# A change to a kernel

A Trainium2 kernel in raw Bass. Each change is traced through the code before it is run; then its result is given, and at the end why.

## The inputs

From the reference program:

~~~python
D_MODEL = 1024
BATCH = 1
SEQ = 1024
DEPTH = 1
CTX_LEN = 256
GRID_W = 64
D_MIX = D_MODEL
RET_HEADS = 4
RET_DK = 64
RET_DV = 128
D_RET_QK = RET_HEADS * RET_DK
D_RET_V = RET_HEADS * RET_DV
FOURIER_GROUPS = 4
FOURIER_CH = 128
D_FOURIER = FOURIER_GROUPS * FOURIER_CH
D_IN = 2 * D_RET_QK + 3 * D_RET_V + D_FOURIER
D_FF = 2816
RET_CHUNK = 128
ROPE_BASE = 10000.0
N_MOD = 9
EPS = 1e-6
kernel_name = "hybrid_retention_fourier_macaron_dit_block"
_drawn_inputs = setup_inputs
def setup_inputs(seed: int = 0) -> dict:
    key = jax.random.key(seed)
    ks = jax.random.split(key, 18)
    f32 = jnp.float32
    nrm = lambda k, shape, s: (jax.random.normal(k, shape, f32) * s)
    gain = lambda k, shape: 1.0 + 0.02 * jax.random.normal(k, shape, f32)
    base_decay = jnp.log(1.0 - 2.0 ** (-5.0 - jnp.arange(RET_HEADS, dtype=f32)))
    ret_log_decay = base_decay[None, None, :] * (1.0 + 0.05 * jax.random.normal(ks[11], (DEPTH, 2, RET_HEADS), f32))
    return {
        "x": nrm(ks[0], (BATCH, SEQ, D_MODEL), 1.0),
        "c": nrm(ks[1], (BATCH, D_MODEL), 1.0),
        "ctx": nrm(ks[2], (BATCH, CTX_LEN, D_MODEL), 1.0),
        "c_ctx": nrm(ks[3], (D_MODEL,), 1.0),
        "w_mod": nrm(ks[4], (DEPTH, D_MODEL, N_MOD * D_MODEL), 0.5 * D_MODEL ** -0.5),
        "b_mod": nrm(ks[5], (DEPTH, N_MOD * D_MODEL), 0.02),
        "norm_ffn1": gain(ks[6], (DEPTH, D_MODEL)),
        "w13_ffn1": nrm(ks[7], (DEPTH, D_MODEL, 2 * D_FF), D_MODEL ** -0.5),
        "w2_ffn1": nrm(ks[8], (DEPTH, D_FF, D_MODEL), D_FF ** -0.5),
        "norm_mix": gain(ks[9], (DEPTH, D_MODEL)),
        "w_in": nrm(ks[10], (DEPTH, D_MODEL, D_IN), D_MODEL ** -0.5),
        "ret_log_decay": ret_log_decay,
        "w_out": nrm(ks[12], (DEPTH, D_MIX, D_MODEL), D_MIX ** -0.5),
        "norm_ffn2": gain(ks[13], (DEPTH, D_MODEL)),
        "w13_ffn2": nrm(ks[14], (DEPTH, D_MODEL, 2 * D_FF), D_MODEL ** -0.5),
        "w2_ffn2": nrm(ks[15], (DEPTH, D_FF, D_MODEL), D_FF ** -0.5),
        "norm_final": gain(ks[16], (D_MODEL,)),
    }
def setup_inputs(seed=0):
    import zlib
    import numpy as np
    out = dict(_drawn_inputs(seed))
    spreads = {}
    factors = {'norm_ffn1': 8.0, 'norm_mix': 32.967, 'norm_ffn2': 22.326, 'norm_final': 8.366}
    for name, (base, spread) in spreads.items():
        noise = np.random.default_rng([zlib.crc32(name.encode()), seed]).standard_normal(out[name].shape)
        drawn = base * np.exp(spread * noise) if base else spread * noise
        out[name] = __import__('jax').numpy.asarray(drawn.astype(out[name].dtype))
    for name, factor in factors.items():
        out[name] = (out[name] * factor).astype(out[name].dtype)
    return out
~~~

## The kernel

This version passes the check below. Parts that the changes do not touch are left out, as marked.

~~~python
from contextlib import ExitStack
import numpy as np
import concourse.bass as bass
from concourse import mybir
from concourse.alu_op_type import AluOpType as ALU
F32 = mybir.dt.float32
F32R = mybir.dt.float32r
ACT = mybir.ActivationFunctionType
P = 128
D = 1024
KT = D // P
SEQ, CTX = 1024, 256
# ... lines 13 to 16 left out
NMOD = 9
H, DK, DV = 4, 64, 128
FG, FC = 4, 128
CH = 128
NCH, NCC = SEQ // CH, CTX // CH
EPS = 1e-6
SLOTS = 3
UNIT = 1024
HALF = 512
NQ = SEQ // 4
UP_UNITS = 6
U_FFN1 = 0
U_MIX = U_FFN1 + UP_UNITS * GROUPS
MIX_GROUPS = (("fu", 4), ("kc", 0), ("vc", 1), ("qk", 0), ("v", 1), ("gf", 2), ("gb", 3))
U_DFT = U_MIX + 4 * len(MIX_GROUPS)
U_OUT = U_DFT + 4
# ... lines 33 to 38 stand in the diff
class Ffn:
    def __init__(self, tag, u0, chunks, gate, with_mods):
        self.tag, self.u0, self.chunks, self.gate, self.with_mods = tag, u0, chunks, gate, with_mods
        self.C = len(chunks)
        self.spans = ((0, 3, 2), (3, NMOD - 2, 1), (NMOD - 2, GROUPS - 1, 0)) if with_mods else ((0, GROUPS - 1, 0),)
class Norm:
    def __init__(self, tag, chunks, shift, scale, gain):
# ... lines 46 to 48 left out
        self.at = {x: n for n, x in enumerate(tiles)}
# ... lines 50 to 69 left out
ALL = LAT + ((1024, 256, 1),)
def slab_offset(nc, slab):
    return nc.lookup_mloc(slab.name).addr
def build(nc, t):
# ... lines 74 to 80 stand in the diff
                                           offset=base + 4 * offset)
        o = 0
        h_lat = place("h_lat", 0, o, shape=[KT, SEQ]); o += KT * SEQ
        O_HCTX = o
        h_ctx = place("h_ctx", 0, o, shape=[KT, CTX]); o += KT * CTX
# ... lines 86 to 91 stand in the diff
        O_R = o
        g_hi = place("g_hi", 0, o, F32R, [2, TOK]); o += 2 * TOK
        g_lo = place("g_lo", 0, o, F32R, [2, TOK]); o += 2 * TOK
        O_SCR = o
        silu_a = [place(f"silu_a{c}", 0, o + at, shape=[HALF // (1 + (c == 2))]) for c, at in enumerate((0, 512, 2048))]
        prod = [place(f"prod{c}", 0, o + at, shape=[HALF // (1 + (c == 2))]) for c, at in enumerate((1024, 1536, 2304))]
        mod_acc_ctx = place("mod_acc_ctx", 0, o + 2560, shape=[D]); o += 3584
        O_MS = o
        mod_stage = place("mod_stage", 0, o, shape=[2, UNIT]); o += 2 * UNIT
        def small(name, *shape):
            nonlocal o
            words = int(np.prod(shape))
# ... lines 104 to 110 stand in the diff
        atmp = small("atmp", KT, 2)
        ghalf = small("ghalf", 2, KT, 2)
        lg = small("lg", 2, H)
        pvec = small("pvec", 2)
        zeta = small("zeta", 2, H)
        dcs = small("dcs", H)
        stats = small("stats", 2 * H, 6)
        mv = small("mv", 2 * H, 2)
        rs = small("rs", 2 * H)
# ... lines 120 to 130 stand in the diff
        ab_out = place("ab_out", 0, O_R, shape=[4, UNIT])
        kc = place("kc", 0, O_R + 4096, shape=[NCC, H * DK])
        v = place("v", 0, O_R + 4608, shape=[NCH + NCC, HALF])
        ut = place("ut", 0, O_R + 4608, shape=[FG, SEQ])
        gbuf_a = place("gbuf_a", 0, O_R + 9728, shape=[2, HALF])
        gbuf_b = place("gbuf_b", 0, O_HCTX, shape=[4, HALF])
        q = O_X
        ret_hi = place("ret_hi", 0, q, F32R, [H, SEQ]); q += H * SEQ
        ret_lo = place("ret_lo", 0, q, F32R, [H, SEQ]); q += H * SEQ
# ... lines 140 to 147 left out
        kz = place("kz", 0, q, shape=[2, H, P]); q += 2048
        gin = place("gin", 0, q, shape=[2, 2, HALF]); q += 2048
        assert q <= O_X + 2 * KT * TOK
        qT = place("qT", 0, O_HCTX, shape=[H, CH])
# ... lines 152 to 168 stand in the diff
        stage_in = [sem(f"stage_in{i}") for i in range(SLOTS)]
        hi_done, lo_done, mix_unit = sem("hi_done"), sem("lo_done"), sem("mix_unit")
        mod_in = [sem(f"mod_in{i}") for i in range(2)]
        mod_mm, mod_ready = sem("mod_mm"), sem("mod_ready")
        gate_ready = sem("gate_ready")
        mod_chain = sem("mod_chain")
        ctx_in, x_in, small_in, cond_ready, ones_set = (sem(n) for n in ("ctx_in", "x_in", "small_in", "cond_ready", "ones_set"))
        pre_in = [sem(f"pre_in{i}") for i in range(4)]
        rope_in = sem("rope_in")
        dve_step, act_prep = sem("dve_step"), sem("act_prep")
        FFN = [Ffn("1", U_FFN1, ALL, 0, True), Ffn("2", U_FFN2, LAT, 1, False)]
        for f in FFN:
            f.up_done, f.silu_done, f.mult_done, f.ghi_done, f.glo_done, f.down_done, f.acc_done = (
                sem(n + f.tag) for n in ("up_done", "silu_done", "mult_done", "ghi_done", "glo_done", "down_done", "acc_done"))
        O_G = O_R
        SPOTS = {"a": ((O_G, O_G + 512), (O_G + 1024, O_G + 1536, O_G + 2048), (O_G + 2304, O_G + 2816, O_G + 3328)),
                 "m": ((O_SCR + 2560, O_SCR + 3072), (O_MS, O_MS + 512, O_MS + 1024), (O_MS + 1280, O_ROPE, O_ROPE + 512)),
                 "b": ((O_HCTX, O_HCTX + 512), (O_MS, O_MS + 512), (O_MS + 1024, O_HCTX + 1024, O_HCTX + 1536)),
                 "f": ((O_HCTX, O_HCTX + 512), (O_MS, O_MS + 512), (O_MS + 1024, O_HCTX + 1024, O_HCTX + 1536))}
        NORM = {}
        for tag, chunks, shift, scale, gain in (("a", ALL, 0, 1, 0), ("m", ALL, 3, 4, 1), ("b", LAT, 6, 7, 2), ("f", LAT, None, None, 3)):
            n = Norm(tag, chunks, shift, scale, gain)
            squares, sums, scaled = SPOTS[tag]
            n.square = [place(f"square{j}_{tag}", 0, at, shape=[HALF]) for j, at in enumerate(squares)]
            n.total = [place(f"total{c}_{tag}", 0, at, shape=[chunks[c][1]]) for c, at in enumerate(sums)]
            n.scaled = [place(f"scaled{j}_{tag}", 0, at, shape=[HALF]) for j, at in enumerate(scaled)]
            n.sq, n.add, n.stat, n.var, n.root, n.rec, n.t, n.hi, n.lo = (
                sem(s + "_" + tag) for s in ("n_sq", "n_add", "n_stat", "n_var", "n_root", "n_rec", "n_t", "n_hi", "n_lo"))
            NORM[tag] = n
        mix_mm, mix_act, mix_dve = sem("mix_mm"), sem("mix_act"), sem("mix_dve")
        ab_spill = [sem(f"ab_spill{i}") for i in range(4)]
        gate_spill = [sem(f"gate_spill{i}") for i in range(6)]
        rope_done = sem("rope_done")
        mask_in, dm_exp, dm_done = sem("mask_in"), sem("dm_exp"), sem("dm_done")
        kz_done, u_mm, u_ev, rec_done = sem("kz_done"), sem("u_mm"), sem("u_ev"), sem("rec_done")
        qq_done, t_mm, t_act, t_dve = sem("qq_done"), sem("t_mm"), sem("t_act"), sem("t_dve")
        s_mm, p_done, o_mm, var_done, root_done, rs_done = (sem(n) for n in ("s_mm", "p_done", "o_mm", "var_done", "root_done", "rs_done"))
# ... lines 206 to 213 stand in the diff
        def h_of(m, chunk):
            start, n, which = chunk
            return h_ctx[:, m, :] if which else h_lat[:, m, start:start + n]
        outs = []
        for name, _ in MIX_GROUPS:
            if name == "fu":
                outs += [("fu", n, (n,), "ad"[n % 2 == 0]) for n in range(8)]
            elif name == "kc":
                outs += [("kc", n, (n,), "a") for n in range(NCC)]
            elif name == "vc":
# ... lines 224 to 230 left out
        for n, (kind, i, banks, who) in enumerate(outs):
            counts[who] += 1
            before = [last_in_bank[b] for b in banks if b in last_in_bank]
            order[kind, i] = (n + 1, who, counts[who], before)
# ... lines 235 to 240 stand in the diff
            pe.matmul(out, wl, xh, start=start, stop=False)
            pe.matmul(out, wh, xl, start=False, stop=False)
            return pe.matmul(out, wh, xh, start=False, stop=stop)
        @block.sync
        def _(sp):
            def unit(u, src, more=0):
                s = u % SLOTS
                sp.wait_ge(lo_done, more + (u - SLOTS + 1 + LO_BIAS))
                sp.dma_start(stage[:, s, :], src).then_inc(stage_in[s], 16)
            sp.dma_start(cond[:, :, :], t["cond"]).then_inc(small_in, 16)
            sp.dma_start(b_mod[:, :], t["b_mod"]).then_inc(small_in, 16)
            sp.dma_start(gains[:, :, :], t["gains"]).then_inc(small_in, 16)
            for dst, name in ((ident[:, :], "ident"), (chan[:, :], "chan"), (pvec[:, :], "pvec")):
                sp.dma_start(dst, t[name]).then_inc(small_in, 16)
            sp.dma_start(lg[:, :, :], t["lg"]).then_inc(small_in, 16)
            for m in range(0, KT, 2):
                sp.dma_start(h_lat[:, m:m + 2, :], t["x"][m:m + 2].rearrange("m p c -> p m c")).then_inc(x_in, 16)
            sp.dma_start(h_ctx[:, :, :], t["ctx"].rearrange("m p c -> p m c")).then_inc(ctx_in, 16)
# ... lines 259 to 261 left out
            def mod_row(group, k):
                sp.wait_ge(mod_chain, KT * group + (k + 1))
                sp.dma_start(mod_stage[:, k % 2, :], t["w_mod"][bass.ds(KT * group + k, 1)].rearrange("o p c -> (o p) c"))\
                    .then_inc(mod_in[k % 2], 16)
            def ffn_units(f, w13, w2):
                def body(i, other_rows, first_rows):
                    for u in range(UP_UNITS):
                        src = w13[bass.ds(4 * i + u, 1)] if u < 4 else w2[bass.ds(2 * i + (u - 4), 1)]
# ... lines 270 to 284 left out
                with sp.Fori(NMOD - 1, GROUPS) as i:
                    body(i, False, False)
            ffn_units(FFN[0], t["w13_1"], t["w2_1"])
            for g, (name, cols) in enumerate(MIX_GROUPS):
                for u in range(4):
                    unit(U_MIX + 4 * g + u, t["w_in"][cols, u])
                if g == 0:
                    sp.wait_ge(NORM["m"].lo, KT * 3)
                    sp.dma_start(rope[:, :, :, :], t["rope"]).then_inc(rope_in, 16)
            for u in range(3):
                unit(U_DFT + u, t["dft"][u])
            sp.wait_ge(mix_mm, len(outs))
# ... lines 297 to 320 stand in the diff
            for c in range(2):
                for m in range(KT):
                    sp.wait_ge(fin_done, c * KT + m + 1)
                    sp.dma_start(t["out"][m, :, c * HALF:(c + 1) * HALF], h_lat[:, m, c * HALF:(c + 1) * HALF]).then_inc(stored, 16)
            sp.wait_ge(stored, 16 * 2 * KT)
        @block.tensor
        def _(pe):
            def sum_partitions(n, c):
                size = n.chunks[c][1]
                pe.wait_ge(n.add, n.added[c])
# ... lines 331 to 333 left out
            def mod_tile(w, col):
                for k in range(KT):
                    mm = pe.matmul(col, w[:, k * P:(k + 1) * P], cond[:, k, :], start=(k == 0), stop=(k == KT - 1))
                return mm
            def ffn(f, n, behind):
                C = f.C
                def down(i, c, m):
                    start, size, _ = f.chunks[c]
                    s4, s5 = (ring(f.u0 + u) % SLOTS for u in (4, 5))
                    step = c * KT + m
# ... lines 344 to 346 left out
                    if step < C:
                        pe.wait_ge(f.silu_done, 2 * C * i + (C + step + 1))
                    elif step < 2 * C:
                        pe.wait_ge(f.mult_done, 2 * C * i + (step + 1))
                    else:
                        pe.wait_ge(f.acc_done, KT * C * i + (step + 1))
                    w = slice(m * P, (m + 1) * P)
                    for j, s in enumerate((s4, s5)):
                        mm = mm3(pe, ps[:, b, 0:size], w_hi[:, s, w], w_lo[:, s, w],
                                 g_hi[:, j, start:start + size], g_lo[:, j, start:start + size], j == 0, j == 1)
                    mm.then_inc(f.down_done, 1)
                def body(i, mod, last=False):
                    for u in range(4):
                        s = ring(f.u0 + u) % SLOTS
                        pe.wait_ge(lo_done, UP_UNITS * i + (f.u0 + u + 1 + LO_BIAS))
                        for c, (start, size, _) in enumerate(f.chunks):
# ... lines 363 to 369 left out
                            for k in range(KT):
                                if u == 0:
                                    pe.wait_ge(n.lo, KT * c + k + 1)
                                w = slice(k * P, (k + 1) * P)
                                mm = mm3(pe, ps[:, b, 0:size], w_hi[:, s, w], w_lo[:, s, w],
                                         x_hi[:, k, start:start + size], x_lo[:, k, start:start + size], k == 0, k == KT - 1)
                            mm.then_inc(f.up_done, 1)
                    if mod:
                        pe.wait_ge(mod_chain, KT * i + (KT + 2))
                        pe.wait_ge(mod_ready, i + 2)
                        for n_ in range(KT):
                            for which in range(mod):
                                acc = mod_acc_ctx if which else mod_acc_lat
                                mm = pe.matmul(ps[:, 6, 2 * n_ + which:2 * n_ + which + 1], acc[:, n_ * P:(n_ + 1) * P],
                                               ones[:, 0:1], start=True, stop=True)
                        mm.then_inc(mod_mm, 1)
# ... lines 386 to 401 left out
            for n in range(2 * KT):
                if n % 4 == 0:
                    pe.wait_ge(pre_in[n // 4], 16)
                mm = mod_tile(mod_pre[:, n, :], ps[:, 4 + n // KT, 2 * (n % KT):2 * (n % KT) + 2])
# ... lines 406 to 416 left out
            for g, (name, _) in enumerate(MIX_GROUPS):
                for u in range(4):
# ... lines 419 to 421 left out
                    for kk in range(2):
# ... lines 423 to 430 left out
                        for n in range(n_out):
# ... lines 432 to 434 left out
                            if name == "fu":
                                fg, c = n // 2, n % 2
                                w = slice(w0 + fg * FC, w0 + (fg + 1) * FC)
                                mm = mm3(pe, ps[:, n, :], w_hi[:, s, w], w_lo[:, s, w],
                                         x_hi[:, k, c * HALF:(c + 1) * HALF], x_lo[:, k, c * HALF:(c + 1) * HALF], k == 0, k == KT - 1)
                            else:
# ... lines 441 to 443 left out
                                mm = mm3(pe, ps[:, bank, 0:w.stop - w.start], x_hi[:, k, tok], x_lo[:, k, tok],
                                         w_hi[:, s, w], w_lo[:, s, w], k == 0, k == KT - 1)
                            if k == KT - 1:
                                mm.then_inc(mix_mm, 1)
                    if u < 3:
                        mm.then_inc(mix_unit, 1)
                if name == "vc":
# ... lines 451 to 453 left out
                    for n in range(NCH):
                        banks_free("ab", n)
                        for fg in range(FG):
                            mm = pe.matmul(ps[:, 4 + 2 * (n % 2) + fg // 2, (fg % 2) * 2 * FC:(fg % 2 + 1) * 2 * FC],
                                           ut[:, fg, n * P:(n + 1) * P], chan[:, :], start=True, stop=True)
                        mm.then_inc(mix_mm, 1)
            pe.wait_ge(mix_act, MIX_A)
            pe.wait_ge(mix_dve, MIX_D)
            for n, st in enumerate(STATES):
# ... lines 463 to 465 left out
                for hd in range(H):
                    mm = pe.matmul(ps[:, 4 + n % 2, hd * DV:(hd + 1) * DV], kz[:, n % 2, hd, :],
                                   v[:, (NCH + st) if st < NCC else st - NCC, hd * DV:(hd + 1) * DV], start=True, stop=True)
                mm.then_inc(u_mm, 1)
            def turn(i):
# ... lines 471 to 475 left out
                for hd in range(H):
                    mm = pe.transpose(ps[0:DK, 1, hd * CH:(hd + 1) * CH], qk[:, i, (H + hd) * DK:(H + hd + 1) * DK], ident[:, :])
                mm.then_inc(t_mm, 1)
            def turn_y(i):
                pe.wait_ge(y_done, i + 1)
                if i:
                    pe.wait_ge(ylo_done, i)
                for hd in range(H):
                    mm = pe.transpose(ps[:, 3, hd * DV:(hd + 1) * DV], y[:, i % 2, hd, :], ident[:, :])
                mm.then_inc(y_mm, 1)
            pe.wait_ge(rope_done, NCH)
            turn(0)
            for i in range(NCH):
# ... lines 489 to 491 left out
                for hd in range(H):
                    mm = pe.matmul(ps[:, 2, hd * CH:(hd + 1) * CH], kT[0:DK, hd, :], qT[0:DK, hd, :], start=True, stop=True)
                mm.then_inc(s_mm, 1)
# ... lines 495 to 497 left out
                pe.wait_ge(t_dve, i + 1)
                if i >= 2:
                    pe.wait_ge(on_done, i - 1)
                elif i == 0:
                    pe.wait_ge(rec_done, NCH)
                for d in range(2):
                    rows = slice(d * DK, (d + 1) * DK)
                    prev = 1 + (i if d == 0 else NCH - 1 - i)
                    for hd in range(H):
                        o_ = ps[:, 4 + 2 * (i % 2) + d, hd * DV:(hd + 1) * DV]
                        pe.matmul(o_, pr[:, d, hd, :], v[:, i, hd * DV:(hd + 1) * DV], start=True, stop=False)
                        mm = pe.matmul(o_, qxT[rows, i % 2, hd, :], ust[rows, prev, hd * DV:(hd + 1) * DV], start=False, stop=True)
# ... lines 510 to 532 stand in the diff
                pe.wait_ge(lo_done, U + 1 + LO_BIAS)
                for c in range(2):
                    n = 2 * m + c
                    if n >= 4:
# ... lines 537 to 556 stand in the diff
                else:
                    r = n.add_at[c, m]
                    if r >= 2:
                        act.wait_ge(n.add, r - 1)
                    dst = n.square[r % 2][:, 0:n.chunks[c][1]]
                act.activation(dst, h_of(m, n.chunks[c]), ACT.Square).then_inc(n.sq, 1)
# ... lines 563 to 565 left out
            def normed_hi(n, c, m):
                if n.shift is None:
# ... lines 568 to 571 left out
                act.activation(x_hi[:, m, start:start + size], n.scaled[q % 3][:, 0:size], ACT.Identity,
                               bias=mods[:, n.shift, m, which:which + 1]).then_inc(n.hi, 1)
# ... lines 574 to 635 left out
            def copy_out(kind, i):
                mm, who, _, _ = order[kind, i]
# ... lines 638 to 646 left out
                elif kind == "ab":
# ... lines 648 to 652 left out
                    act.dma_start(ab_dram[i], ab_out[:, i % 4, :]).then_inc(ab_spill[i % 4], 16)
                elif kind == "qk":
                    if i == 1:
                        for n in range(4):
                            act.wait_ge(ab_spill[n], 32)
                    act.activation(qk[:, i, 0:H * DK], ps[:, i, 0:H * DK], ACT.Copy)
                    act.activation(qk[:, i, H * DK:HALF], ps[:, i, H * DK:HALF], ACT.Copy, scale=DK ** -0.5).then_inc(mix_act, 1)
                elif kind == "v":
                    act.activation(v[:, i, :], ps[:, i, :], ACT.Copy).then_inc(mix_act, 1)
# ... lines 662 to 684 left out
            for n, st in enumerate(STATES):
# ... lines 686 to 689 left out
                act.activation(ust[DK:P, bw, :], ps[DK:P, 4 + n % 2, :], ACT.Copy).then_inc(u_ev, 1)
# ... lines 691 to 701 left out
            def turned(i):
                act.wait_ge(t_mm, i + 1)
                if i:
                    act.wait_ge(t_dve, i)
                act.activation(qT[:, :, :], ps[:, 0, :].rearrange("p (h c) -> p h c", h=H), ACT.Copy).then_inc(q_turned, 1)
                act.activation(kT[0:DK, :, :], ps[0:DK, 1, :].rearrange("p (h c) -> p h c", h=H), ACT.Copy).then_inc(t_act, 1)
            def normalise(i):
                act.wait_ge(var_done, i + 1)
                act.activation(rs[:, :], rs[:, :], ACT.Sqrt).then_inc(root_done, 1)
                act.wait_ge(rs_done, i + 1)
                if i >= 2:
                    act.wait_ge(y_done, i - 1)
                for d in range(2):
                    for hd in range(H):
                        n = d * H + hd
                        a = act.activation(on[:, i % 2, d, hd, :], ps[:, 4 + 2 * (i % 2) + d, hd * DV:(hd + 1) * DV], ACT.Identity,
                                           scale=rs[:, n:n + 1], bias=nmr[:, n:n + 1])
                a.then_inc(on_done, 1)
            def y_hi(i):
                act.wait_ge(y_mm, i + 1)
# ... lines 722 to 749 stand in the diff
                hi(U_OUT + m + 3)
                for c in range(2):
                    act.wait_ge(out_acc, 2 * m + c + 1)
                    square(n, c, m)
# ... lines 754 to 756 left out
                for m in range(KT):
                    normed_hi(n, c, m)
            ffn(FFN[1], NORM["f"])
# ... lines 760 to 770 stand in the diff
                    return
                r = n.add_at[c, m]
                pool.wait_ge(n.sq, n.at[c, m] + 1)
                if r:
                    pool.wait_ge(n.add, r)
                pool.tensor_tensor(n.total[c][:, :], n.total[c][:, :], n.square[r % 2][:, 0:n.chunks[c][1]], ALU.add).then_inc(n.add, 1)
            def ffn(f, behind):
                end = f.u0 + UP_UNITS * GROUPS == U_END
                with pool.Fori(0, GROUPS - 1) as i:
                    for u in range(UP_UNITS):
                        lo(f.u0 + u + SLOTS, i)
# ... lines 782 to 792 left out
            for u in range(SLOTS):
                lo(u)
            ffn(FFN[0], NORM["m"])
            for u in range(U_MIX + SLOTS, U_DFT):
                lo(u)
            def gate(i):
                pool.wait_ge(on_done, i + 1)
                pool.wait_ge(gate_in[i % 2], 16 * (i // 2 + 1))
                o2 = on[:, i % 2, :, :, :].rearrange("p d h c -> p d (h c)")
                pool.tensor_tensor(o2, o2, gin[:, i % 2, :, :], ALU.mult).then_inc(gated, 1)
                pool.wait_ge(gated, i + 1)
# ... lines 804 to 820 stand in the diff
                    add_square(NORM["b"], c, m)
            ffn(FFN[1], NORM["f"])
        @block.vector
        def _(dve):
            steps = [0]
            def step(ins):
                steps[0] += 1
                ins.then_inc(dve_step, 1)
                dve.wait_ge(dve_step, steps[0])
# ... lines 830 to 839 left out
            def rsqrt(n, c):
                dve.wait_ge(n.stat, c + 1)
                r = n.total[c][:, :]
                dve.tensor_scalar(r, ps[:, 7 - c % 2, 0:n.chunks[c][1]], 1.0 / D, EPS, ALU.mult, ALU.add).then_inc(n.var, 1)
                dve.wait_ge(n.root, c + 1)
                dve.reciprocal(r, r).then_inc(n.rec, 1)
            def normed_lo(n, q):
                c, m = divmod(q, KT)
                start, size, which = n.chunks[c]
                dve.wait_ge(n.hi, q + 1)
                x = slice(start, start + size)
                dve.scalar_tensor_tensor(x_lo[:, m, x], n.scaled[q % 3][:, 0:size], mods[:, n.shift, m, which:which + 1],
                                         x_hi[:, m, x].bitcast(F32), ALU.add, ALU.subtract).then_inc(n.lo, 1)
            def normed(n, c, m):
# ... lines 854 to 861 left out
                if q >= 3:
                    dve.wait_ge(n.lo, q - 2)
# ... lines 864 to 871 left out
            def ffn(f, behind):
                C = f.C
                def mod_rows(i, k, mod):
# ... lines 875 to 877 left out
                    for which in range(mod):
                        acc = mod_acc_ctx if which else mod_acc_lat
                        w = mod_stage[:, k % 2, :]
                        s_ = cond[:, k, which:which + 1]
# ... lines 882 to 962 left out
            def copy_out(kind, i):
                mm, who, _, _ = order[kind, i]
# ... lines 965 to 1004 left out
            def state(j):
                if j:
                    dve.wait_ge(rec_done, j)
# ... lines 1008 to 1010 left out
                a.then_inc(rec_done, 1)
            def twice(i):
                if i:
                    dve.wait_ge(t_mm, i)
# ... lines 1015 to 1033 left out
            def turned(i):
                dve.wait_ge(q_turned, i + 1)
                if i >= 2:
                    dve.wait_ge(o_mm, i - 1)
                dve.tensor_tensor(qxT[:, i % 2, :, :], qT[:, :, :], xiT[:, :, :], ALU.mult)\
                    .then_inc(t_dve, 1)
            def decayed(i):
                dve.wait_ge(s_mm, i + 1)
                if i:
                    dve.wait_ge(o_mm, i)
                for d in range(2):
                    a = dve.tensor_tensor(pr[:, d, :, :], ps[:, 2, :].rearrange("p (h c) -> p h c", h=H), dm[:, d, :, :], ALU.mult)
                a.then_inc(p_done, 1)
            def moments(i):
                dve.wait_ge(o_mm, i + 1)
                if i:
                    dve.wait_ge(on_done, i)
                for n in range(2 * H):
                    a = dve.bn_stats(stats[:, n, :], ps[:, 4 + 2 * (i % 2) + n // H, (n % H) * DV:(n % H + 1) * DV])
                step(a)
                for n in range(2 * H):
                    a = dve.bn_aggr(mv[:, n, :], stats[:, n, :])
                step(a)
                dve.tensor_scalar(rs[:, :], mv[:, :, 1], EPS, None, ALU.add).then_inc(var_done, 1)
                dve.wait_ge(root_done, i + 1)
                step(dve.reciprocal(rs[:, :], rs[:, :]))
                dve.scalar_tensor_tensor(nmr[:, :], mv[:, :, 0], -1.0, rs[:, :], ALU.mult, ALU.mult).then_inc(rs_done, 1)
            def y_lo(i):
                dve.wait_ge(yhi_done, i + 1)
                cc = slice(i * CH, (i + 1) * CH)
                dve.tensor_tensor(ret_lo[:, :, cc], ps[:, 3, :].rearrange("p (h c) -> p h c", h=H), ret_hi[:, :, cc].bitcast(F32), ALU.subtract)\
                    .then_inc(ylo_done, 1)
            dve.wait_ge(dm_done, 2)
# ... lines 1067 to 1076 stand in the diff
                if i < NCH - 2:
# ... lines 1078 to 1107 stand in the diff
                    n = 2 * m + c
                    dve.wait_ge(out_mm, n + 1)
                    hh = h_lat[:, m, c * HALF:(c + 1) * HALF]
                    dve.scalar_tensor_tensor(hh, ps[:, n % 4, :], mods[:, 5, m, 0:1], hh, ALU.mult, ALU.add).then_inc(out_acc, 1)
# ... lines 1112 to 1119 left out
def constants():
# ... lines 1121 to 1132 left out
    chan = np.concatenate([np.cos(a), np.sin(a)], 1) / np.sqrt(SEQ * FC)
# ... lines 1134 to 1136 left out
    dft = np.stack([np.cos(a), -np.sin(a)], 0).reshape(2, 2, P, 4 * NQ).transpose(1, 0, 2, 3).reshape(4, P, 4 * NQ)
# ... lines 1138 to 1176 left out
~~~

## The check

Each version is built for the chip and then run in the instruction-level simulator with its race detector on. The run must end, and the outputs must be finite and agree with the reference within bounds. A version can fail by a data race, a semaphore race, a deadlock, NaN or inf, wrong values, a read of memory that it has not written, or a refusal by the build. The simulator fills memory that was never written with NaN and refuses most reads of bytes that still belong to an earlier tile.

## Change 1, to the kernel above

~~~diff
--- before.py
+++ after.py
@@ -33,6 +33,9 @@
 U_FFN2 = U_OUT + KT
 U_END = U_FFN2 + UP_UNITS * GROUPS
 STATES = tuple(range(NCC)) + tuple(NCC + c for j in range(NCH // 2) for c in (j, NCH - 1 - j))
+WORDS = 53208
+BRANCHES = (0, 2, 1, 3)
+FOUR_BANKS = (0, 1, 2, 4)
 LO_BIAS = SLOTS
 def ring(u):
     return u if u < U_DFT else u - 4
@@ -74,7 +77,7 @@
     ctx = ExitStack()
     with ctx:
         sem = lambda name: ctx.enter_context(nc.semaphore(name))
-        slab = ctx.enter_context(nc.sbuf_tensor("slab", [P, 53000], F32))
+        slab = ctx.enter_context(nc.sbuf_tensor("slab", [P, WORDS], F32))
         base = slab_offset(nc, slab)
         def place(name, words, offset, dtype=F32, shape=None):
             return nc.alloc_sbuf_tensor_at(name, [P, words] if shape is None else [P, *shape], dtype,
@@ -86,6 +89,7 @@
         O_X = o
         x_hi = place("x_hi", 0, o, F32R, [KT, TOK]); o += KT * TOK
         x_lo = place("x_lo", 0, o, F32R, [KT, TOK]); o += KT * TOK
+        O_W = o
         w_hi = place("w_hi", 0, o, F32R, [SLOTS, UNIT]); o += SLOTS * UNIT
         w_lo = place("w_lo", 0, o, F32R, [SLOTS, UNIT]); o += SLOTS * UNIT
         stage = place("stage", 0, o, shape=[SLOTS, UNIT]); o += SLOTS * UNIT
@@ -104,7 +108,6 @@
             x = place(name, 0, o, shape=list(shape)); o += words + (-words) % 8
             return x
         mods = small("mods", NMOD, KT, 2)
-        b_mod = small("b_mod", NMOD * KT)
         gains = small("gains", 4, KT)
         cond = small("cond", KT, 2)
         acol = small("acol", 3, KT, 2)
@@ -120,11 +123,13 @@
         nmr = small("nmr", 2 * H)
         ones = small("ones", P)
         ident = small("ident", P)
-        chan = small("chan", 2 * FC)
         O_ROPE = o
         rope = small("rope", NCH, 2, DK // 2)
         rtmp = small("rtmp", 2, 2 * H, DK // 2)
-        assert o <= 53000, o
+        O_LAST = o
+        chan = small("chan", 2 * FC)
+        b_mod = small("b_mod", NMOD * KT)
+        assert max(o, O_LAST + 512) <= WORDS, o
         mod_acc_lat = place("mod_acc_lat", 0, O_ROPE, shape=[D])
         mod_pre = place("mod_pre", 0, O_X, shape=[2 * KT, UNIT])
         qk = place("qk", 0, O_R, shape=[NCH, HALF])
@@ -152,17 +157,21 @@
         kT = place("kT", 0, O_HCTX + 512, shape=[H, CH])
         y = place("y", 0, O_HCTX + 1024, shape=[2, H, DV])
         dm = place("dm", 0, O_R + 9728, shape=[2, H, CH])
+        df_hi = place("df_hi", 0, O_W, F32R, [4, UNIT])
+        df_lo01 = place("df_lo01", 0, O_W + 4096, F32R, [2, UNIT])
+        df_lo23 = place("df_lo23", 0, O_R, F32R, [2, UNIT])
+        df_lo = [(df_lo01 if u < 2 else df_lo23)[:, u % 2, :] for u in range(4)]
         q = O_TMP
-        df_hi = place("df_hi", 0, q, F32R, [4, UNIT]); q += 4096
-        df_lo = place("df_lo", 0, q, F32R, [4, UNIT]); q += 4096
         z_hi = place("z_hi", 0, q, F32R, [4, 2, 2, FC]); q += 2048
         z_lo = place("z_lo", 0, q, F32R, [4, 2, 2, FC]); q += 2048
+        abuf = [place("abuf0", 0, O_R + 2048, shape=[4, 2, 2, FC]), place("abuf1", 0, q, shape=[4, 2, 2, FC])]; q += 2048
+        out_hi = place("out_hi", 0, q, F32R, [SLOTS, UNIT]); q += SLOTS * UNIT
+        out_lo = place("out_lo", 0, q, F32R, [SLOTS, UNIT]); q += SLOTS * UNIT
         assert q <= O_X + 2 * KT * TOK
-        four_hi = place("four_hi", 0, O_R, F32R, [FG, SEQ])
-        four_lo = place("four_lo", 0, O_R + 4096, F32R, [FG, SEQ])
-        abuf = place("abuf", 0, O_R + 8192, shape=[4, 2, 2, FC])
-        zf = place("zf", 0, O_HCTX, shape=[4, 2, 2, FC])
-        ebuf = place("ebuf", 0, O_ROPE, shape=[2, 2, 2, FC])
+        four_hi = place("four_hi", 0, O_R + 4096, F32R, [FG, SEQ])
+        four_lo = [place(f"four_lo{fg}", 0, at, F32R, [SEQ]) for fg, at in enumerate((O_R + 8192, O_R + 9216, O_HCTX, O_HCTX + 1024))]
+        ebuf = [[place(f"ebuf{n}{j}", 0, at, shape=[2, 2, FC]) for j, at in enumerate(ats)]
+                for n, ats in enumerate(((O_ROPE, O_ROPE + 512), (O_R + 10240, O_LAST)))]
         ps = ctx.enter_context(nc.psum_tensor("ps", [P, 8, HALF], F32))
         ab_dram = nc.dram_tensor("ab_dram", (NCH, P, UNIT), F32).ap()
         gate_dram = nc.dram_tensor("gate_dram", (NCH, P, 2, HALF), F32).ap()
@@ -206,8 +215,9 @@
         xi_done, gated, q_turned = sem("xi_done"), sem("gated"), sem("q_turned")
         on_done, y_done, y_mm, yhi_done, ylo_done = (sem(n) for n in ("on_done", "y_done", "y_mm", "yhi_done", "ylo_done"))
         gate_in = [sem(f"gate_in{i}") for i in range(2)]
-        ab_in, z_done, zhi_done, zlo_done, f_mm, fhi_done, flo_done = (
-            sem(n) for n in ("ab_in", "z_done", "zhi_done", "zlo_done", "f_mm", "fhi_done", "flo_done"))
+        ab_in = [sem(f"ab_in{i}") for i in range(2)]
+        z_done, zhi_done, zlo_done, f_mm, fhi_done, flo_done = (
+            sem(n) for n in ("z_done", "zhi_done", "zlo_done", "f_mm", "fhi_done", "flo_done"))
         out_mm, out_acc = sem("out_mm"), sem("out_acc")
         fin_done, stored = sem("fin_done"), sem("stored")
         block = ctx.enter_context(nc.Block())
@@ -235,6 +245,16 @@
             for b in banks:
                 last_in_bank[b] = (who, counts[who])
         MIX_A, MIX_D = counts["a"], counts["d"]
+        def halves(u):
+            if U_DFT <= u < U_OUT:
+                return df_hi[:, u - U_DFT, :], df_lo[u - U_DFT]
+            s_ = ring(u) % SLOTS
+            if U_OUT <= u < U_FFN2:
+                return out_hi[:, s_, :], out_lo[:, s_, :]
+            return w_hi[:, s_, :], w_lo[:, s_, :]
+        def z_of(n):
+            fg, j = divmod(n, 4)
+            return abuf[fg % 2][:, j, :, :, :] if j < 2 else ebuf[fg % 2][j - 2][:, :, :, :]
         def wait_copied(e, who, count):
             e.wait_ge(mix_act if who == "a" else mix_dve, count)
         def mm3(pe, out, wh, wl, xh, xl, start, stop):
@@ -297,24 +317,30 @@
             sp.dma_start(masks[:, :], t["masks"]).then_inc(mask_in, 16)
             for n in range(6):
                 sp.wait_ge(gate_spill[n], 16 * len(range(n, 2 * NCH, 6)))
+            def group_in(fg):
+                if fg == 0:
+                    for n in range(4):
+                        sp.wait_ge(ab_spill[n], 16 * 2)
+                    sp.wait_ge(t_mm, NCH)
+                elif fg == 1:
+                    sp.wait_ge(o_mm, NCH)
+                    sp.wait_ge(t_dve, NCH)
+                else:
+                    sp.wait_ge(z_done, 4 * (fg - 1))
+                    sp.wait_ge(zlo_done, 4 * (fg - 2) + 2)
+                sp.dma_start(abuf[fg % 2][:, :, :, :, :].rearrange("p j t a c -> p (j t) (a c)"),
+                             ab_dram[:, :, fg * 2 * FC:(fg + 1) * 2 * FC].rearrange("t p c -> p t c")).then_inc(ab_in[fg % 2], 16)
             for i in range(NCH):
+                if i == NCH - 1:
+                    group_in(0)
                 if i >= 2:
                     sp.wait_ge(y_done, i - 1)
                 sp.dma_start(gin[:, i % 2, :, :], gate_dram[i]).then_inc(gate_in[i % 2], 16)
-            unit(U_DFT + 3, t["dft"][3])
-            for n in range(4):
-                sp.wait_ge(ab_spill[n], 16 * 2)
-            for g in range(FG):
-                if g == 0:
-                    sp.wait_ge(y_mm, NCH)
-                    sp.wait_ge(ylo_done, NCH)
-                else:
-                    sp.wait_ge(z_done, g)
-                sp.dma_start(abuf[:, :, :, :, :].rearrange("p j t a c -> p (j t) (a c)"),
-                             ab_dram[:, :, g * 2 * FC:(g + 1) * 2 * FC].rearrange("t p c -> p t c")).then_inc(ab_in, 16)
-                if g == 0:
-                    for u in range(3):
-                        unit(U_OUT + u, t["w_out"][u])
+                if i == 3:
+                    unit(U_DFT + 3, t["dft"][3])
+            for n in range(3):
+                group_in(n + 1)
+                unit(U_OUT + n, t["w_out"][n])
             for u in range(3, KT):
                 unit(U_OUT + u, t["w_out"][u])
             ffn_units(FFN[1], t["w13_2"], t["w2_2"])
@@ -510,23 +536,22 @@
                 mm.then_inc(o_mm, 1)
                 if i >= 2:
                     turn_y(i - 2)
-            turn_y(NCH - 2)
-            turn_y(NCH - 1)
             pe.wait_ge(lo_done, U_DFT + 4 + LO_BIAS)
+            pe.wait_ge(on_done, NCH - 1)
+            for n in range(4 * FG):
+                s = BRANCHES[n % 4]
+                pe.wait_ge(zlo_done, n + 1)
+                if n >= 4:
+                    pe.wait_ge(flo_done, n - 3)
+                for ta in range(4):
+                    w = z_hi[:, n % 4, ta // 2, ta % 2, :], z_lo[:, n % 4, ta // 2, ta % 2, :]
+                    cols = slice(s * NQ, (s + 1) * NQ)
+                    mm = mm3(pe, ps[:, FOUR_BANKS[n % 4], 0:NQ], *w, df_hi[:, ta, cols], df_lo[ta][:, cols], ta == 0, ta == 3)
+                mm.then_inc(f_mm, 1)
+                if n in (1, 5):
+                    turn_y(NCH - 2 + n // 4)
+            pe.wait_ge(flo_done, 4 * FG)
             pe.wait_ge(ylo_done, NCH)
-            for fg in range(FG):
-                pe.wait_ge(zlo_done, fg + 1)
-                for s in range(4):
-                    n = 4 * fg + s
-                    if n >= 8:
-                        pe.wait_ge(flo_done, n - 7)
-                    b = n % 8
-                    for ta in range(4):
-                        w = z_hi[:, s, ta // 2, ta % 2, :], z_lo[:, s, ta // 2, ta % 2, :]
-                        cols = slice(s * NQ, (s + 1) * NQ)
-                        mm = mm3(pe, ps[:, b, 0:NQ], *w, df_hi[:, ta, cols], df_lo[:, ta, cols], ta == 0, ta == 3)
-                    mm.then_inc(f_mm, 1)
-            pe.wait_ge(flo_done, 4 * FG)
             for m in range(KT):
                 U = U_OUT + m
                 s = ring(U) % SLOTS
@@ -537,20 +562,20 @@
                         pe.wait_ge(out_acc, n - 3)
                     cols = slice(c * HALF, (c + 1) * HALF)
                     for k in range(KT):
-                        xh, xl = (ret_hi[:, k, cols], ret_lo[:, k, cols]) if k < H else (four_hi[:, k - H, cols], four_lo[:, k - H, cols])
+                        xh, xl = (ret_hi[:, k, cols], ret_lo[:, k, cols]) if k < H else (four_hi[:, k - H, cols], four_lo[k - H][:, cols])
                         w = slice(k * P, (k + 1) * P)
-                        mm = mm3(pe, ps[:, n % 4, :], w_hi[:, s, w], w_lo[:, s, w], xh, xl, k == 0, k == KT - 1)
+                        mm = mm3(pe, ps[:, n % 4, :], out_hi[:, s, w], out_lo[:, s, w], xh, xl, k == 0, k == KT - 1)
                     mm.then_inc(out_mm, 1)
             for c in range(2):
                 sum_partitions(NORM["b"], c)
             ffn(FFN[1], NORM["b"], NORM["f"])
         @block.scalar
         def _(act):
-            def hi(u, i=None, dst=None):
+            def hi(u, i=None):
                 s = u % SLOTS
                 landed = 16 * (u // SLOTS + 1)
                 act.wait_ge(stage_in[s], landed if i is None else i * (16 * UP_UNITS // SLOTS) + landed)
-                act.activation(w_hi[:, ring(u) % SLOTS, :] if dst is None else dst, stage[:, s, :], ACT.Copy).then_inc(hi_done, 1)
+                act.activation(halves(u)[0], stage[:, s, :], ACT.Copy).then_inc(hi_done, 1)
             def square(n, c, m):
                 if m == 0:
                     dst = n.total[c][:, :]
@@ -722,28 +747,34 @@
                 act.activation(ret_hi[:, :, i * CH:(i + 1) * CH], ps[:, 3, :].rearrange("p (h c) -> p h c", h=H), ACT.Copy)\
                     .then_inc(yhi_done, 1)
             turned(0)
-            for i in range(NCH + 2):
+            for i in range(NCH):
                 if i < NCH - 1:
                     turned(i + 1)
-                if 1 <= i <= NCH:
+                if i >= 1:
                     normalise(i - 1)
                 if i >= 2:
                     y_hi(i - 2)
-            act.wait_ge(ylo_done, NCH)
-            act.wait_ge(rec_done, NCH)
-            for u in range(4):
-                hi(U_DFT + u, dst=df_hi[:, u, :])
-            for u in range(3):
-                hi(U_OUT + u)
-            for fg in range(FG):
-                act.wait_ge(z_done, fg + 1)
-                if fg:
-                    act.wait_ge(f_mm, 4 * fg)
-                act.activation(z_hi[:, :, :, :, :], zf[:, :, :, :, :], ACT.Copy).then_inc(zhi_done, 1)
-                for s in range(4):
-                    n = 4 * fg + s
-                    act.wait_ge(f_mm, n + 1)
-                    act.activation(four_hi[:, fg, s:SEQ:4], ps[:, n % 8, 0:NQ], ACT.Copy).then_inc(fhi_done, 1)
+                if i < 4:
+                    hi(U_DFT + i)
+            def z_hi_of(n):
+                act.wait_ge(z_done, n + 1)
+                if n >= 4:
+                    act.wait_ge(f_mm, n - 3)
+                else:
+                    act.wait_ge(o_mm, NCH)
+                act.activation(z_hi[:, n % 4, :, :, :], z_of(n), ACT.Copy).then_inc(zhi_done, 1)
+            for n in range(4):
+                z_hi_of(n)
+            normalise(NCH - 1)
+            for n in range(4 * FG):
+                act.wait_ge(f_mm, n + 1)
+                act.activation(four_hi[:, n // 4, BRANCHES[n % 4]:SEQ:4], ps[:, FOUR_BANKS[n % 4], 0:NQ], ACT.Copy).then_inc(fhi_done, 1)
+                if n < 4 * (FG - 1):
+                    z_hi_of(n + 4)
+                if n in (1, 5):
+                    y_hi(NCH - 2 + n // 4)
+                if n in (6, 8, 10):
+                    hi(U_OUT + (n - 6) // 2)
             n = NORM["b"]
             for m in range(KT):
                 act.wait_ge(out_mm, 2 * m + 2)
@@ -760,11 +791,10 @@
         @block.gpsimd
         def _(pool):
             pool.memset(ones[:, :], 1.0).then_inc(ones_set, 1)
-            def lo(u, i=None, dst=None, src=None):
+            def lo(u, i=None):
                 s = u % SLOTS
                 pool.wait_ge(hi_done, u + 1 if i is None else UP_UNITS * i + (u + 1))
-                r = ring(u)
-                a, b = (w_hi[:, r % SLOTS, :], w_lo[:, r % SLOTS, :]) if dst is None else (src, dst)
+                a, b = halves(u)
                 pool.tensor_tensor(b, stage[:, s, :], a.bitcast(F32), ALU.subtract).then_inc(lo_done, 1)
             def add_square(n, c, m):
                 if m == 0:
@@ -804,17 +834,22 @@
                 if i >= 2:
                     pool.wait_ge(y_mm, i - 1)
                 pool.tensor_tensor(y[:, i % 2, :, :], on[:, i % 2, 0, :, :], on[:, i % 2, 1, :, :], ALU.add).then_inc(y_done, 1)
-            for i in range(NCH):
+            for i in range(NCH - 1):
                 gate(i)
-            for u in range(4):
-                lo(U_DFT + u, dst=df_lo[:, u, :], src=df_hi[:, u, :])
-            for u in range(3):
-                lo(U_OUT + u)
-            for fg in range(FG):
-                pool.wait_ge(zhi_done, fg + 1)
-                pool.tensor_tensor(z_lo[:, :, :, :, :].rearrange("p a b c d -> p (a b c d)"),
-                                   zf[:, :, :, :, :].rearrange("p a b c d -> p (a b c d)"),
-                                   z_hi[:, :, :, :, :].bitcast(F32).rearrange("p a b c d -> p (a b c d)"), ALU.subtract).then_inc(zlo_done, 1)
+                if i < 2:
+                    lo(U_DFT + i)
+                elif i == 5:
+                    pool.wait_ge(t_mm, NCH)
+                    lo(U_DFT + 2)
+                    lo(U_DFT + 3)
+            for n in range(4 * FG):
+                pool.wait_ge(zhi_done, n + 1)
+                pool.tensor_tensor(z_lo[:, n % 4, :, :, :], z_of(n), z_hi[:, n % 4, :, :, :].bitcast(F32), ALU.subtract)\
+                    .then_inc(zlo_done, 1)
+                if n == 3:
+                    gate(NCH - 1)
+                if n in (11, 13, 15):
+                    lo(U_OUT + (n - 11) // 2)
             for m in range(KT):
                 lo(U_OUT + m + 3)
                 for c in range(2):
@@ -1067,10 +1102,9 @@
             dve.wait_ge(xi_done, 2 * H)
             turned(0)
             twice(1)
-            for i in range(NCH + 3):
-                if i < NCH:
-                    decayed(i)
-                if 1 <= i <= NCH:
+            for i in range(NCH):
+                decayed(i)
+                if i >= 1:
                     moments(i - 1)
                 if i < NCH - 1:
                     turned(i + 1)
@@ -1078,30 +1112,36 @@
                     twice(i + 2)
                 if i >= 3:
                     y_lo(i - 3)
+            y_lo(NCH - 3)
             def butterflies(fg):
-                dve.wait_ge(ab_in, 16 * (fg + 1))
-                x02, x13 = abuf[:, 0:2, :, :, :].rearrange("p j t a c -> p (j t a c)"), abuf[:, 2:4, :, :, :].rearrange("p j t a c -> p (j t a c)")
-                step(dve.tensor_tensor(ebuf[:, :, :, :, :].rearrange("p j t a c -> p (j t a c)"), x02, x13, ALU.add))
-                step(dve.tensor_tensor(x13, x02, x13, ALU.subtract))
-                if fg:
-                    dve.wait_ge(zlo_done, fg)
-                e0, e1, d0, d1 = ebuf[:, 0, :, :, :], ebuf[:, 1, :, :, :], abuf[:, 2, :, :, :], abuf[:, 3, :, :, :]
-                flat = lambda a: a.rearrange("p t a c -> p (t a c)")
-                dve.tensor_tensor(flat(zf[:, 0, :, :, :]), flat(e0), flat(e1), ALU.add)
-                dve.tensor_tensor(flat(zf[:, 2, :, :, :]), flat(e0), flat(e1), ALU.subtract)
-                dve.tensor_tensor(zf[:, 1, :, 0, :], d0[:, :, 0, :], d1[:, :, 1, :], ALU.subtract)
-                dve.tensor_tensor(zf[:, 1, :, 1, :], d0[:, :, 1, :], d1[:, :, 0, :], ALU.add)
-                dve.tensor_tensor(zf[:, 3, :, 0, :], d0[:, :, 0, :], d1[:, :, 1, :], ALU.add)
-                dve.tensor_tensor(zf[:, 3, :, 1, :], d0[:, :, 1, :], d1[:, :, 0, :], ALU.subtract).then_inc(z_done, 1)
+                x, e = [abuf[fg % 2][:, j, :, :, :] for j in range(4)], [eb[:, :, :, :] for eb in ebuf[fg % 2]]
+                dve.wait_ge(ab_in[fg % 2], 16 * (fg // 2 + 1))
+                if fg >= 2:
+                    dve.wait_ge(zlo_done, 4 * (fg - 1))
+                for j in range(2):
+                    dve.tensor_tensor(e[j], x[j], x[2 + j], ALU.add)
+                for j in range(2):
+                    a = dve.tensor_tensor(x[2 + j], x[j], x[2 + j], ALU.subtract)
+                step(a)
+                dve.tensor_tensor(x[0], e[0], e[1], ALU.add).then_inc(z_done, 1)
+                dve.tensor_tensor(x[1], e[0], e[1], ALU.subtract).then_inc(z_done, 1)
+                dve.wait_ge(z_done, 4 * fg + 2)
+                d0, d1 = x[2], x[3]
+                dve.tensor_tensor(e[0][:, :, 0, :], d0[:, :, 0, :], d1[:, :, 1, :], ALU.subtract)
+                dve.tensor_tensor(e[0][:, :, 1, :], d0[:, :, 1, :], d1[:, :, 0, :], ALU.add).then_inc(z_done, 1)
+                dve.tensor_tensor(e[1][:, :, 0, :], d0[:, :, 0, :], d1[:, :, 1, :], ALU.add)
+                dve.tensor_tensor(e[1][:, :, 1, :], d0[:, :, 1, :], d1[:, :, 0, :], ALU.subtract).then_inc(z_done, 1)
             butterflies(0)
-            for fg in range(FG):
-                if fg < FG - 1:
+            moments(NCH - 1)
+            for n in range(4 * FG):
+                fg, s = n // 4, BRANCHES[n % 4]
+                if n % 4 == 0 and fg < FG - 1:
                     butterflies(fg + 1)
-                for s in range(4):
-                    n = 4 * fg + s
-                    dve.wait_ge(fhi_done, n + 1)
-                    dve.tensor_tensor(four_lo[:, fg, s:SEQ:4], ps[:, n % 8, 0:NQ], four_hi[:, fg, s:SEQ:4].bitcast(F32), ALU.subtract)\
-                        .then_inc(flo_done, 1)
+                dve.wait_ge(fhi_done, n + 1)
+                dve.tensor_tensor(four_lo[fg][:, s:SEQ:4], ps[:, FOUR_BANKS[n % 4], 0:NQ], four_hi[:, fg, s:SEQ:4].bitcast(F32), ALU.subtract)\
+                    .then_inc(flo_done, 1)
+                if n in (1, 5):
+                    y_lo(NCH - 2 + n // 4)
             step(dve.tensor_scalar(ghalf[:, 1, :, 0:1], mods[:, 8, :, 0:1], 0.5, None, ALU.mult))
             for m in range(KT):
                 for c in range(2):
~~~

### Trace

1. The hunks in order.
 - Constants: `WORDS = 53208`, `BRANCHES`, `FOUR_BANKS = (0, 1, 2, 4)`.
 - Slab: `b_mod` and `chan` move to the end, after `O_LAST`.
 - Buffers: `df_hi` and `df_lo01` go over `O_W`, `df_lo23` over `O_R`. There are two `abuf`, split `four_lo`, split `ebuf`, and new `out_hi`/`out_lo`. `zf` is gone.
 - Semaphores: `ab_in` becomes two.
 - Helpers: `halves` and `z_of`.
 - sync: `group_in`; `unit(U_DFT + 3)` at i == 3; `U_OUT` units interleaved.
 - PE: Fourier per branch, with `turn_y(6)`, `turn_y(7)` after n = 1, 5.
 - ACT, Pool and DVE: the retention tail is interleaved with Fourier.

2. Space. 53208 words × 4 = 212832 bytes; the Trainium skill gives about 208 KiB usable, 212992 bytes. That leaves almost nothing. `O_LAST + 512` must fit: chan is 256 words and b_mod 72, so the second `ebuf` piece (2·2·128 = 512 words) overlies chan, b_mod and 184 further words. Old o was at most 53000; new maximum is old o − 328 + 512 = old o + 184, at most 53184. It fits. chan's last reader is the `fu` stage and b_mod's the modulations, both before retention.

3. Layout of `O_W`. w_hi, w_lo and stage are 3072 words each. df_hi is O_W..4096, df_lo01 4096..6144, so together exactly w_hi + w_lo; stage is untouched. The first `hi(U_DFT + 0)` writes w_hi slots 0 after `normalise`/`turned(1)` in trip i = 0 on ACT. Last readers of w are the mix matmuls; ACT has passed copies of every bank, and `turned(0)` waits `t_mm`, a PE completion later than all mix matmuls. Closed. Pool's reads of w_hi for mix lo precede `lo_done`, which PE waited on for those matmuls.

4. O_R map, from the printed offsets: qk 0..4096, kc 4096..4608, v 4608..9728 (10 × 512), dm 9728..10752. g_hi and g_lo occupy 4·1280 = 5120 words, then SCR 3584, MS 2048, so 10752 ends O_MS. df_lo23 is 0..2048, qk chunks 0 to 3; abuf0 2048..4096, qk chunks 4 to 7; four_hi 4096..8192; four_lo0 8192..9216; four_lo1 9216..10240; ebuf10 10240..10752.
 Who reads qk late? PE `turn(i)` transposes and DVE `twice(i)`. Pool waits `t_mm, NCH` before `lo(U_DFT + 2)`; `turn(7)` follows `twice(7)` presumably, since its q half comes from qq, and `turn`'s waits are left out. t_mm 8 implies qq was built. Closed for df_lo23.

5. Would Pool's wait `t_mm, 8` at i == 5 deadlock? Pool has finished gate(0..5), gates 6 pending. PE calls turn(i+1) in trip i, so turn(7) lies in trip 6 (exact line left out, 489–497). Trip 6 requires `on_done ≥ 5` at the o step; turn_y(4) ends trip 6. Before turn(7), trip 5 ends with turn_y(3), needing `y_done` 4, `ylo_done` 3. Pool has given y_done 6. ylo_done 3 comes from y_lo(2) in DVE trip 5, after `moments(4)`, which needs o_mm 5. `yhi_done` 3 comes from y_hi(2) in ACT trip 4. DVE `twice(7)` in trip 5 precedes y_lo(2). turn(7) also needs ACT `turned(6)`. No demand on Pool beyond gate 5. Closed.

6. abuf0 load: `group_in(0)` at sync i == 7, before gin(7), waits ab_spill and t_mm 8. Sync reaches i = 7 having met y_done 5 at i = 6. The prior write to O_R+2048 is qk, and readers are done. ab_in[0] counts 16 then 32, and the second DMA waits z_done and zlo_done, so they are serialised. gin(7) needs y_done 6. Fine.

7. `unit(U_DFT + 3)` at i == 3 waits `lo_done` for unit U_DFT + 0's lo, which Pool gives after gate(0). ACT `hi(U_DFT)` is in trip 0. Units U_DFT..+2 were issued earlier. Closed. In the out loop, `unit(U_OUT + 0)` needs lo of U_DFT+1 and +1 needs U_DFT+2, and so on; group_in(1) precedes it and waits o_mm, t_dve.

8. abuf1 lies at O_TMP + 4096, overwriting retention temporaries. Lines 140–147 are left out, so which arrays sit where is partly unseen: kz and gin are last. z_hi at O_TMP is gated by o_mm 8. What still lives after o_mm 8? `on` (read by gate(7)), gin, and the outputs ret_hi/lo before O_TMP. New total from O_TMP: 2048·3 + 6144 = 12288, against the old 12288 (4096·2+2048·2). So the region has the same size. X is 2·8·1280 = 20480, minus ret 8192 = 12288: it fills to the end. kz and gin therefore lie inside out_hi/out_lo or nearby.

9. on is 2·2·4·128 = 2048 words, and gin 2048. What protects them? gate(7) runs on Pool after n == 3, and it reads on[1] and gin[1]. Before that, z_hi(0..3), z_lo(0..3) and abuf1 are written. Where are `on` and `gin`? Temporaries printed include ust, qxT (4·2·128 = 1024), pr (1024), xiT (512), kz 1024, gin 2048, on 2048, and ust (9 or 10 × 512). O_TMP's own definition is in 140–147, so the position of `on` cannot be fixed. Ust at 9·512 or more, with qxT, pr and xiT, are dead after o_mm 8 and t_dve 8, which are exactly the waits for z and abuf1. out_hi is written by ACT only after n = 6, by which f_mm 7 is met; Pool's gate(7) is earlier, since f_mm 7 needs zlo_done 7, issued after gate(7) on Pool. Consistent with on and gin in the upper half.

10. PSUM banks. o for i = 7 uses 6, 7; for i = 6 uses 4, 5. Fourier uses 0, 1, 2, 4. PE waits `on_done, 7`, freeing bank 4. Bank 0 and 1: `t_act` 8 reads; `o` of i = 7 waits t_dve 8, which follows q_turned; bank 1's kT copy precedes scores(7), which need t_act. Bank 2 is freed by `p_done`, required for o(7). Bank 3 remains for turn_y. Does moments(7) and normalise(7) on banks 6, 7 conflict with Fourier? No.

11. Scheduling around the tail. ACT: z_hi_of(0..3) need z_done 4 from butterflies(0). DVE: loop i = 7 gives moments(6) (on_done 6), y_lo(4); then `y_lo(5)` waits yhi_done 6, from ACT y_hi(5) in trip 7, which waits y_mm 6: turn_y(5) in PE trip 7, needing y_done 6. Good. normalise(6) in trip 7 gives on_done 7. Next butterflies(0), then moments(7): waits on_done 7, root_done 8. ACT after four z_hi: normalise(7) meets var_done 8. Before it z_hi needs only z_done. Good.
 Pool: gate(6) needs gate_in and on_done 7, y_mm 5; then z_lo 0..3, gate(7): on_done 8, gate_in[1] 64, y_mm 6. z_lo 4 next. DVE: butterflies(1) before fhi 1, waits ab_in[1]: sync group_in(1) is immediate. butterflies(2) at n = 4 waits ab_in[0] 32: z_done 4, zlo_done 2, plus unit(U_OUT), needing lo U_DFT+1. Then zlo_done 4. Sync group_in(2) is ordered after unit(U_OUT+0). Good. group_in(3): z_done 8, zlo_done 6.

12. group_in(2) overwrites all abuf0 (x0..x3). z_done 4 says DVE's reads of d0, d1 completed, if increments are in order; zlo_done 2 covers z_of(0,1). ACT's reads precede Pool's. ebuf reuse is gated by `zlo_done 4(fg−1)`. Good. ACT z_hi(n+4) at n: f_mm n+1 met. Pool z_lo(n+4) overwrites z_lo after f_mm through zhi. Good.

13. turn_y(6) after n = 1 on PE: y_done 7 and ylo_done 6. turn_y(7) after n = 5: y_done 8 (gate(7)), ylo_done 7: DVE y_lo(6) after n = 1, waiting yhi_done 7, which ACT gives after n = 1: y_mm 7. ACT at n = 1 does z_hi_of(5) first, z_done 6 from butterflies(1). Good. f_mm at n = 4 needs zlo_done 5, flo_done 1. DVE y_lo(7) after n = 5 waits yhi_done 8. Bank 3 is free of Fourier. y write at gate(7) waits y_mm 6, releasing y[1] from 5.

14. four_hi over kc, v: the first write follows f_mm 1, hence o_mm 8. four_lo1 and ebuf10 over v and dm: o_mm 8 precedes. four_lo2/3 at O_HCTX..+2048: overlays qT, kT and y (O_HCTX+1024..2048). four_lo3 is written at n = 12, y's last read is turn_y(7), after n = 5 on PE; DVE's fhi 13 needs f_mm 13, later on PE. four_lo2 over qT, kT: dead. gbuf_b spilled. ebuf0 at O_ROPE..+1024: rope and rtmp total 512 + 512, and Pool is not known to use rtmp.

15. Unit order: ACT `hi(U_OUT)` at n = 6, 8, 10; Pool lo at n = 11, 13, 15. hi(U_OUT+2) needs stage_in after sync's unit, needing lo_done of U_DFT+3: fine. After the out loop, `hi(U_OUT + m + 3)` for m ≥ 5 is U_FFN2's first units, into w_hi ring slots, over df_hi; f_mm is 16 then. For U_OUT slots, m+3 overwrites out slot m after out_mm 2m+2. Stage square "b" and MS spots start with O_MS words: O_MS = O_R+8704, so square/total overlay four_lo0 and four_lo1!

16. Norm "b" spots: square at O_HCTX, O_HCTX+512, totals at O_MS, O_MS+512. Norm b's squares run inside the out loop while PE still reads four_lo for later m. O_MS recomputed: TOK = 1280, g_hi and g_lo 2560 each → 5120; silu at 0.., SCR advances 3584 → 8704. four_lo0 is 8192..9216 and four_lo1 9216..10240; total0 is 8704..9216, total1 9216..9728. square0/1 cover O_HCTX..+1024, four_lo2. `square(n, c, 0)` writes `n.total[c]` at m = 0 on ACT after out_mm 2, while PE's output units m = 1..7 still read four_lo[0]. In the old code four_lo was O_R+4096..8192 and nothing of it overlaid O_MS or O_HCTX.

17. Could a line order this? ACT waits `out_mm, 2m+2`, `out_acc`; line 754–756 is after the m loop's square, and the m = 1 matmul needs only hi of a later unit, already ahead. No printed wait makes PE finish out_mm 16 before the square. PE reads four_lo[0] columns 512..1023 (c = 1, k = 4) for m = 1..7 after the m = 0 squares land: 8704 is column 512 of four_lo0. So PE reads squares of h in place of the low half, and the accesses overlap with no order.

18. Ranking. The unordered ACT write of `total0_b` against PE's reads of `four_lo0` is met on every schedule. The same conflict makes wrong values, but the race detector comes first. No deadlock was found, so the run should reach the output projection and be stopped there by a data race.

Verdict before the run: it fails with a data race (chance of passing: 6 in 100).

### Result

The version failed with a data race.

~~~text
RaceCondition: Single-core race (core 0)
WRITE(total1_b_147) without proper synchronization with prior op READ(four_lo1_121) which is PE instruction #6607, but this WRITE is only synchronized with PE instructions through #6590.
Prior Instruction I-4931 :  PE Matmult out=[dt.float32@ps_set+1024:[[4096, 128], [1, 512]]] in=[dt.float32r@four_lo1_121_set:[[1024, 128], [1, 512]], dt.float32r@out_hi_117_set+2688:[[3072, 128], [1, 128]]] start_tensor_calc=False stop_tensor_calc=False tile_size=(128, 128) tile_position=(0, 0) 
Current Instruction I-6902 : ACT Activation wait:S[out_acc]>=2 out=[dt.float32@total1_b_147_set:[[512, 128], [1, 512]]] in=[dt.float32@h_lat_49_set+512:[[8192, 128], [1, 512]], 0, 1, 0] func=ActivationFunctionType.Square  update:S[n_sq_b]++1
  Fi
~~~

## Trying a fix

Steps 16 and 17 found it: `total1_b` starts at O_R+9216, where `four_lo1` starts. PE #6607, 17 past #6590, is the second product of k = 5 for m = 1, c = 0. Norm "b" needs totals and squares outside every `four_lo` piece; the squares overlie `four_lo2`.

~~~diff
--- before.py
+++ after.py
@@ -193,5 +193,5 @@
         SPOTS = {"a": ((O_G, O_G + 512), (O_G + 1024, O_G + 1536, O_G + 2048), (O_G + 2304, O_G + 2816, O_G + 3328)),
                  "m": ((O_SCR + 2560, O_SCR + 3072), (O_MS, O_MS + 512, O_MS + 1024), (O_MS + 1280, O_ROPE, O_ROPE + 512)),
-                 "b": ((O_HCTX, O_HCTX + 512), (O_MS, O_MS + 512), (O_MS + 1024, O_HCTX + 1024, O_HCTX + 1536)),
+                 "b": ((O_G, O_G + 512), (O_G + 1024, O_G + 1536), (O_MS + 1024, O_HCTX + 1024, O_HCTX + 1536)),
                  "f": ((O_HCTX, O_HCTX + 512), (O_MS, O_MS + 512), (O_MS + 1024, O_HCTX + 1024, O_HCTX + 1536))}
         NORM = {}
~~~

Squares and totals take O_R..O_R+2048, which held `df_lo23`. Its last reads precede `f_mm` 16, and ACT's wait for `out_mm` 2 follows them; `four_hi` starts only at O_R+4096. The `scaled` tiles are written after the projection. The risk is `g_hi`, which likely follows `mult_done` and so the norm's work on DVE, as norm "a" already relies on. A later fault hidden by this stop weighs more. Chance of passing: 85 in 100.

The patched version passed the check.

The pass confirms that the squares and totals of norm "b" now lie clear of every live buffer there; the patched version was not run on a chip. It cures the fault by placement, adds no wait, and gives up no overlap and no part of the change. The `scaled` tiles still overlie `four_lo`; that they come after the projection, like the remark on `g_hi`, rests partly on left-out lines.

## Why change 1 failed

Two accesses of the same bytes on different engines, at least one of them a write, need a wait between them that covers that very access, under whatever names the bytes are placed; this comes from the code and the message. Before the change `four_hi` and `four_lo` filled O_R to O_R + 8192, and these spots held the dead `abuf` and `zf`. On a chip nothing keeps the squares from replacing low halves that later m still reads (not run).

The trace in hindsight. Steps 15 to 17 decided it: the recounted `O_MS` and the missing wait. The trace settled on `total0_b` against `four_lo0`, a real overlap whose first unordered read by PE is at n = 3 (the read at n = 1 is covered by `out_mm` 2). The run stopped at n = 2 on the other pair, which step 16's numbers already contain.

False: step 2, "chan's last reader is the `fu` stage"; the last printed read is the "ab" matmul under `if name == "vc":`. Step 17, "needs only hi of a later unit"; m = 1 waits `lo_done` for its own unit, U_OUT + 1. Step 3 also puts `normalise` in ACT's trip i = 0, where `if i >= 1:` skips it. Step 15 places the U_FFN2 units "After the out loop", but `hi(U_OUT + m + 3)` takes them inside it, at m = 5 to 7; and of the spots it names only the totals lie on `four_lo0` and `four_lo1`, the squares on `four_lo2`, as step 16 says. Step 11's "z_hi needs only z_done" leaves out the `act.wait_ge(o_mm, NCH)` that `z_hi_of` makes for n below 4.

Steps 4, 5, 8, 9 and 10 leaned on left-out lines for retention temporaries or for the waits of `turn` and PE's score and output steps. The pass of the patched version shows no simulator fault in that layout and in the tail's waits.

To carry over. When a change moves a long-lived buffer in a hand-placed slab, compare its new byte range with every fixed scratch spot that is in use while the buffer is, including spots the diff leaves alone, and check which loop trip the writer's wait covers.
